# A change to a kernel

A Trainium2 kernel in raw Bass. Each change is traced through the code before it is run; then its result is given, and at the end why.

## The inputs

From the reference program:

~~~python
D_MODEL = 1024
BATCH = 1
SEQ = 128
DEPTH = 2
DEC_BATCH = 1
DEC_SEQ = 1024
PAST_LEN = 256
GRID_W = 64
N_EVEN = (DEPTH + 1) // 2
N_ODD = DEPTH // 2
MOD_CHUNKS = 6
EPS = 1e-6
CONV_DIM = D_MODEL // 2
CONV_W = 3
N_Q_HEADS = 8
N_KV_HEADS = 2
GQA_GROUP = N_Q_HEADS // N_KV_HEADS
HEAD_DIM = (D_MODEL // 2) // N_Q_HEADS
WINDOW = 128
ATTN_BLOCK = 128
ROPE_BASE = 10000.0
AB_IN = 3 * CONV_DIM + (N_Q_HEADS + 2 * N_KV_HEADS) * HEAD_DIM
AB_OUT = CONV_DIM + N_Q_HEADS * HEAD_DIM
GLA_HEADS = 4
GLA_DK = (D_MODEL // 2) // GLA_HEADS
GLA_DV = D_MODEL // GLA_HEADS
GLA_RANK = 16
GLA_GATE_NORM = 16.0
GLA_CHUNK = 64
GLA_IN = 2 * GLA_HEADS * GLA_DK + 2 * GLA_HEADS * GLA_DV + 2 * GLA_RANK
D_FF = 4 * D_MODEL
NEG_INF = -1e30
kernel_name = 'hybrid_diffusion_conv_swa_gla_step'
_drawn_inputs = setup_inputs
def setup_inputs(seed: int = 0) -> dict:
    key = jax.random.key(seed)
    ks = jax.random.split(key, 24)
    f32 = jnp.float32
    def nrm(k, shape, s):
        return jax.random.normal(k, shape, f32) * s
    return {
        'x_prompt': nrm(ks[0], (BATCH, SEQ, D_MODEL), 1.0),
        'x_sample': nrm(ks[1], (DEC_BATCH, DEC_SEQ, D_MODEL), 1.0),
        'cache_k': nrm(ks[2], (DEC_BATCH, N_EVEN, PAST_LEN, N_KV_HEADS, HEAD_DIM), 1.0),
        'cache_v': nrm(ks[3], (DEC_BATCH, N_EVEN, PAST_LEN, N_KV_HEADS, HEAD_DIM), 1.0),
        'state_fwd': nrm(ks[4], (DEC_BATCH, N_ODD, GLA_HEADS, GLA_DK, GLA_DV), 0.5),
        'state_bwd': nrm(ks[5], (DEC_BATCH, N_ODD, GLA_HEADS, GLA_DK, GLA_DV), 0.5),
        'c': nrm(ks[6], (DEC_BATCH, D_MODEL), 1.0),
        'c_ctx': nrm(ks[7], (D_MODEL,), 1.0),
        'mod_w': nrm(ks[8], (DEPTH, D_MODEL, MOD_CHUNKS * D_MODEL), D_MODEL ** -0.5),
        'mod_b': nrm(ks[9], (DEPTH, MOD_CHUNKS * D_MODEL), 0.02),
        'norm_g': 1.0 + nrm(ks[10], (DEPTH, 4, D_MODEL), 0.05),
        'ab_w_in': nrm(ks[11], (N_EVEN, D_MODEL, AB_IN), D_MODEL ** -0.5),
        'conv_w': nrm(ks[12], (N_EVEN, CONV_W, CONV_DIM), CONV_W ** -0.5),
        'attn_sink': nrm(ks[13], (N_EVEN, N_Q_HEADS), 1.0),
        'ab_w_out': nrm(ks[14], (N_EVEN, AB_OUT, D_MODEL), AB_OUT ** -0.5),
        'gla_w_in': nrm(ks[15], (N_ODD, D_MODEL, GLA_IN), D_MODEL ** -0.5),
        'gla_gate_w': nrm(ks[16], (N_ODD, 2, GLA_RANK, GLA_HEADS * GLA_DK), GLA_RANK ** -0.5),
        'gla_gate_b': nrm(ks[17], (N_ODD, 2, GLA_HEADS * GLA_DK), 0.1),
        'gla_norm_g': 1.0 + nrm(ks[18], (N_ODD, GLA_DV), 0.05),
        'gla_w_out': nrm(ks[19], (N_ODD, GLA_HEADS * GLA_DV, D_MODEL), (GLA_HEADS * GLA_DV) ** -0.5),
        'mlp_w1': nrm(ks[20], (DEPTH, D_MODEL, D_FF), D_MODEL ** -0.5),
        'mlp_w2': nrm(ks[21], (DEPTH, D_FF, D_MODEL), D_FF ** -0.5),
    }
def setup_inputs(seed=0):
    import zlib
    import numpy as np
    out = dict(_drawn_inputs(seed))
    spreads = {}
    factors = {'cache_k': 3.552,
     'cache_v': 3.131,
     'state_fwd': 25.86,
     'state_bwd': 29.274,
     'attn_sink': 8.0,
     'gla_norm_g': 8.595}
    for name, (base, spread) in spreads.items():
        noise = np.random.default_rng([zlib.crc32(name.encode()), seed]).standard_normal(out[name].shape)
        drawn = base * np.exp(spread * noise) if base else spread * noise
        out[name] = __import__('jax').numpy.asarray(drawn.astype(out[name].dtype))
    for name, factor in factors.items():
        out[name] = (out[name] * factor).astype(out[name].dtype)
    return out
~~~

## The kernel

This version passes the check below. Parts that the changes do not touch are left out, as marked.

~~~python
from contextlib import ExitStack, contextmanager
import numpy as np
import concourse.bass as bass
from concourse import mybir
ALU = mybir.AluOpType
ACT = mybir.ActivationFunctionType
F32 = mybir.dt.float32
F32R = mybir.dt.float32r
U8 = mybir.dt.uint8
AX_X = mybir.AxisListType.X
P = 128
D = 1024
DC = D // P
TILES = 9
TOK = TILES * P
GROUPS = 3
GT = TILES // GROUPS
GN = GT * P
LAT = TOK - P
EPS = 1e-6
KINDS = 6
CONV = D // 2
CC = CONV // P
HD = 64
# ... lines 25 to 29 left out
DV = 256
RANK = 16
ZR = 2 * RANK
GLA_IN = 3104
GATE_NORM = 16.0
LEVELS = [64, 32, 16, 8, 4, 2, 1]
# ... lines 36 to 41 stand in the diff
class Tally:
    def __init__(self, start=()):
        self.n = dict(start)
        self.i = None
        self.per = {}
    def last(self, sem, lag=0):
        v = self.n.get(sem.name, 0) - lag
        if self.i is not None and self.per.get(sem.name, 0):
            v = self.i * self.per[sem.name] + v
        return v
    def next(self, sem, n=1):
        self.n[sem.name] = self.n.get(sem.name, 0) + n
        return self.last(sem)
    add = next
# ... lines 56 to 58 left out
        before = dict(self.n)
# ... lines 60 to 67 left out
def build(nc, io):
    base = 16512
    Q = TILES * D * 4
    RA, RB, RC, RD = (base + i * Q for i in range(4))
    RW = base + 4 * Q
    PANEL = D * 4
    RS = RW + 3 * SLOTS * PANEL
# ... lines 75 to 84 stand in the diff
        return at(name, [P, TILES, chunks, P], dt, r)
    conv_f = at("conv_f", [P, CC, TOK], F32, RD)
    conv_lo = at("conv_lo", [P, CC, TOK], F32R, RD)
    conv_hi = at("conv_hi", [P, CC, TOK], F32R, RD + Q // 2)
    at_hi = [at(f"at_hi{g}", [P, CC, GN], F32R, RC + 8 * 4 * GN * g) for g in range(GROUPS)]
    at_lo = [at(f"at_lo{g}", [P, CC, GN], F32R, RC + 8 * 4 * GN * g + 16 * GN) for g in range(GROUPS)]
    q_t = at("q_t", [P, 4, TOK], F32, RB)
    k_t = at("k_t", [P, TOK], F32, RB + 18432)
# ... lines 93 to 111 left out
    v_n = at("v_n", [P, TILES, P], F32, RB + 23040)
# ... lines 113 to 124 left out
    HG = DC * GN * 4
# ... lines 126 to 131 left out
    h0 = [pair_of(f"h0{n}", [P] + hg, RA + HG * n, RC + HG * n) for n in range(GROUPS)]
# ... lines 133 to 141 left out
    p_lo = [at(f"p_lo{s}", [P, DC, P], F32R, RW + 2 * PANEL * order4[s]) for s in range(SLOTS)]
    p_hi = [at(f"p_hi{s}", [P, DC, P], F32R, RW + 2 * PANEL * order4[s] + PANEL) for s in range(SLOTS)]
# ... lines 144 to 173 left out
    vec2 = at("vec2", [P, P], F32, k + 1536)
    mods = at("mods", [P, 2, KINDS, DC, 2], F32, k + 2048)
    sink = at("sink", [P, 8], F32, k + 2880)
    eps = at("eps", [P, 1], F32, k + 2912)
    one1 = at("one1", [P, 1], F32, k + 2944)
    junk_n = at("junk_n", [P, D], mybir.dt.bfloat16, k + 3104)
    st_n = at("st_n", [P, 2, 4, 4, TILES], F32, k + 5152)
    assert k + 6592 <= nc.sbuf_usable_end
    rows1 = at("rows1", [P, P], F32, RS)
    rows2 = at("rows2", [P, P], F32, RS + 512)
# ... lines 184 to 186 left out
    with ExitStack() as ctx:
        ps = ctx.enter_context(nc.psum_tensor("ps", [P, 8, 512], F32))
        psf = ps[:, :, :].rearrange("p b n -> p (b n)")
# ... lines 190 to 196 stand in the diff
        cond_turned = sem("cond_turned")
        mod_turned = sem("mod_turned")
        mod_added = sem("mod_added")
        unit_done = [sem(f"unit_done{i}") for i in range(UNIT_BANKS)]
        unit_read = [sem(f"unit_read{i}") for i in range(UNIT_BANKS)]
# ... lines 202 to 204 left out
        v_turned = sem("v_turned")
# ... lines 206 to 208 left out
        first_in = [sem(f"first_in{i}") for i in range(GROUPS)]
        mod_rows = sem("mod_rows")
# ... lines 211 to 213 left out
        vec_turned = sem("vec_turned")
        vec_copied = sem("vec_copied")
        csil_ready = sem("csil_ready")
        mods_ready = sem("mods_ready")
# ... lines 218 to 221 left out
        pan_lo = sem("pan_lo")
# ... lines 223 to 231 left out
        pre_root = sem("pre_root")
        x_new = sem("x_new")
        xn_ready = sem("xn_ready")
        tr_done = sem("tr_done")
        tr_read = sem("tr_read")
        h_ready = sem("h_ready")
# ... lines 238 to 303 left out
        N_CONST = 6
        O_BANK, TURN_BANK, ROWS_BANK, ROPE_BANK, KC_BANK = 3, 3, 2, 7, 5
        ROUNDS = 2 * KINDS - 2
        LATE = ROUNDS * DC
        IN_PANELS = 2 + 4 + 3 * CC
# ... lines 309 to 316 stand in the diff
        MIXED = [(g, part) for g in range(GROUPS) for part in (1, 0)]
        MIX_CHUNKS = tuple(range(CC, DC)) + tuple(range(CC))
# ... lines 319 to 329 left out
        def pair_of_unit(u):
            return u - CONV_UNIT if u >= CONV_UNIT else None
# ... lines 332 to 335 left out
            return psf[:, (4 + 2 * u) * 512:(6 + 2 * u) * 512]
        def weights(p):
# ... lines 338 to 344 stand in the diff
            mod_unit += [CONV_UNIT + s] * ((2, 2, 0) if last else (0, 2, 2) if late_burst else (2, 1, 1))[s % 3]
        assert len(mod_unit) == LATE
# ... lines 347 to 358 stand in the diff
            half = r % 2
            return x[:, P + 512 * half:P + 512 * (half + 1)], slice(512 * half, 512 * (half + 1))
        def reads(u):
            return unit_read[u % UNIT_BANKS], u // UNIT_BANKS + 1
# ... lines 363 to 387 left out
        def act_makes_hi(g, c):
            return g > 0 and c % 3 == 2
# ... lines 390 to 392 left out
        def _(sp):
# ... lines 394 to 421 left out
            def in_panel(p):
                w_in = io["ab_w_in"][0]
                if p < 2:
                    feed([(0, P, 0, DC, columns(w_in[:, 4 * CONV:4 * CONV + 2 * P], p))], p % 3)
                elif p < 6:
                    qw = w_in[:, 3 * CONV:4 * CONV].rearrange("(k p) (u j n) -> u j p k n", p=P, u=2, n=HD)
                    feed([(0, P, HD * u, HD * (u + 1), qw[u, p - 2]) for u in range(2)], p % 3)
                else:
                    i, part = divmod(p - 6, 3)
                    part = (1, 2, 0)[part]
                    feed([(0, P, 0, DC, columns(w_in[:, part * CONV:(part + 1) * CONV], i))], p % 3)
            def late_mod(k):
                if k >= MODS:
                    sp.wait_ge(modp_used, FIRST_USED + k - MODS + 1)
                layer, kind = divmod(k // DC + 2, KINDS)
# ... lines 437 to 463 stand in the diff
                sp.dma_start(dst, src).then_inc(rope_in, 16)
            for dst, src in ((kc_n[:], io["cache_k"][0, 0].rearrange("(t p) h d -> p t (h d)", p=P)),
                             (v_c[:], io["cache_v"][0, 0].rearrange("(t p) h d -> p t (h d)", p=P)),
# ... lines 467 to 473 stand in the diff
                        late_mod(k + MODS)
            for p in range(3):
                feed(out_rows(0, out_chunk(0, p)))
            sp.wait_ge(modp_used, FIRST_USED + LATE)
            sp.sem_inc(pan_used, 1)
            feed(out_rows(0, out_chunk(0, 3)))
            def load_x(layer, n):
                if layer == 0:
                    if n == 0:
                        sp.dma_start(xt[0][:, 0, :], io["x_prompt"][0]).then_inc(x_loaded[0], 16)
                        sp.dma_start(xt[0][:, 1:3, :], io["x_sample"][0, 0:2 * P].rearrange("(t p) d -> p t d", p=P)).then_inc(
# ... lines 485 to 559 left out
                    out.append(("M", tile, level))
# ... lines 561 to 584 left out
            return e_ready, factor_at[("M" if kind == "g" else kind, tile, level)] + 1
# ... lines 586 to 661 left out
        def _(act):
# ... lines 663 to 671 left out
            def own(ins):
                ins.then_inc(act_own, 1)
                act.wait_ge(act_own, T.next(act_own))
# ... lines 675 to 679 left out
            def turn_take(bank, g, layer, kind, c, hi=None):
                act.wait_ge(tr_done, T.next(tr_done))
                n = turned[0]
                turned[0] += 1
                if n >= 2:
                    act.wait_ge(h_ready, n - 1)
                for out in ([h32[n % 2][:]] if hi is None else [h32[n % 2][:], hi]):
                    for lo, up, cond in conds(g):
                        last = nc.scalar.activation(out[:, lo * P:up * P], ps[:, bank, lo * P:up * P], ACT.Identity,
                                                    bias=mods[:, layer, kind, c, cond:cond + 1],
                                                    scale=mods[:, layer, kind + 1, c, cond:cond + 1])
                last.then_inc(tr_read, 1)
# ... lines 692 to 716 stand in the diff
                    nc.scalar.activation(dst, src, ACT.Copy, scale=1.0 if p < 2 else HD ** -0.5).then_inc(unit_read[b], 1)
                    return
                i, part = divmod(p - 6, 3)
                if part == 1:
                    if i:
                        act.wait_ge(conv_y, i)
                    else:
                        act.wait_ge(u_clear, 1)
                    if n == 0:
                        nc.scalar.activation(u_cv[:, 1:P + 1], ps[:, b, 0:P], ACT.Copy)
                        nc.scalar.activation(u_cv[:, P + 3:GN + 3], ps[:, b, P:GN], ACT.Copy).then_inc(unit_read[b], 1)
                    else:
                        nc.scalar.activation(u_cv[:, GN * n + 3:GN * (n + 1) + 3], src, ACT.Copy).then_inc(unit_read[b], 1)
                    return
                if part == 2:
                    act.wait_ge(conv_u, GROUPS * i + n + 1)
# ... lines 733 to 756 stand in the diff
                for u in range(2):
                    act.wait_ge(s_max, 2 * p + u + 1)
                    nc.scalar.activation(wide(out[u])[:, 0:n], s_bank(u)[:, 0:n], ACT.Exp, bias=x[:, 1, u:u + 1],
                                         accum_out=x[:, 2, u:u + 1])
                    head = p % 4 + 4 * u
                    nc.scalar.activation(x[:, 3, u:u + 1], sink[:, head:head + 1], ACT.Exp,
                                         bias=x[:, 1, u:u + 1]).then_inc(s_exp, 1)
# ... lines 764 to 769 left out
            def output_take(p):
                b, j = divmod(p, 4)
                act.wait_ge(pv_ready, p + 1)
                nc.scalar.activation(q_t[:, j, b * P:(b + 1) * P], ps[:, O_BANK, 2 * P:3 * P], ACT.Copy).then_inc(ao_taken, 1)
            def mixed_hi(i):
                g, part = MIXED[i]
                cols = slice(GN * g, GN * (g + 1))
                if part == 0:
                    act.wait_ge(conv_m, GROUPS * (CC - 1) + g + 1)
                    act.wait_ge(cache_out, 32)
                    nc.scalar.activation(conv_hi[:, :, cols], conv_f[:, :, cols], ACT.Copy).then_inc(mix_hi, 1)
                else:
                    if g:
                        act.wait_ge(ao_taken, PAIRS)
                    nc.scalar.activation(at_hi[g][:], q_t[:, :, cols], ACT.Copy).then_inc(mix_hi, 1)
            split = [0]
            def panel_hi(pieces=1, width=P):
                s = split[0] % SLOTS
                split[0] += 1
                panel_split_hi(s, pieces, width)
            for u in range(UNITS):
                p, n = divmod(u, GROUPS)
                pair = pair_of_unit(u)
                for q in rows_after(u):
                    late_rows(q)
                if pair is not None:
# ... lines 796 to 802 stand in the diff
                if u == UNITS - 3:
# ... lines 804 to 814 stand in the diff
                    nc.scalar.activation(kc_t[:], ps[:, KC_BANK, 0:2 * P], ACT.Copy)
                    nc.scalar.activation(k_out[:], ps[:, KC_BANK, 2 * P:3 * P], ACT.Copy).then_inc(kc_read, 1)
                    act.wait_ge(kc_read, 1)
                    act.dma_start(io["new_cache_k"][0, 0].rearrange("s h d -> s (h d)"), k_out[:]).then_inc(cache_out, 16)
                    act.dma_start(io["new_cache_v"][0, 0].rearrange("s h d -> s (h d)"), v_n[:, 0, :]).then_inc(cache_out, 16)
            output_take(PAIRS - 1)
            def post_square(layer, part, g, t):
                slot = OUT_SLOTS[g][t] if part == 0 else t
                act.wait_ge(acc_done[slot], T.next(acc_done[slot]))
                i = 3 * g + t
                own(nc.scalar.activation(junk_n[:], acc(slot), ACT.Square, scale=1.0 / 32, accum_out=st_n[:, layer, 2 * part, 0, i:i + 1]))
                nc.scalar.activation(st_n[:, layer, 2 * part, 1, i:i + 1], st_n[:, layer, 2 * part, 0, i:i + 1], ACT.Sqrt,
                                     bias=eps[:, 0:1]).then_inc(post_root, 1)
            def pre_square(layer, part, g):
                for t in range(GT):
# ... lines 830 to 834 left out
                    own(nc.scalar.activation(junk_n[:], xt[layer][:, i, :], ACT.Square, scale=1.0 / 32,
                                             accum_out=st_n[:, layer, 2 * part + 1, 0, i:i + 1]))
# ... lines 837 to 1088 left out
                    exp_factor("M", tile, level)
# ... lines 1090 to 1161 left out
        def _(dve):
            T = Tally()
            V = nc.vector
            def own(ins):
                ins.then_inc(dve_own, 1)
                dve.wait_ge(dve_own, T.next(dve_own))
            V.memset(ones[:], 1.0).then_inc(dve_set, 1)
            V.memset(eps[:], EPS).then_inc(dve_set, 1)
            V.memset(csil[:], 0.0).then_inc(dve_set, 1)
            dve.sem_inc(sq_ready, 2)
            T.add(sq_ready, 2)
            def split_lo(s, width=P):
# ... lines 1174 to 1186 stand in the diff
                turned[0] += 1
                dve.wait_ge(tr_read, T.next(tr_read))
# ... lines 1189 to 1196 stand in the diff
            dve.wait_ge(vec_copied, 2)
            for layer in range(2):
# ... lines 1199 to 1224 stand in the diff
                V.tensor_tensor(m, x, m, ALU.add).then_inc(mod_added, 1)
            def rope(r):
# ... lines 1227 to 1230 left out
                V.tensor_tensor(rt2[:], ps[:, ROPE_BANK, :], sinT[:, cols], ALU.mult).then_inc(rope_read, 1)
                own(V.tensor_tensor(x, x, cosT[:, cols], ALU.mult))
                dve.wait_ge(rope_read, r + 1)
                V.tensor_tensor(x, x, rt2[:], ALU.add).then_inc(rope_done, 1)
# ... lines 1235 to 1299 left out
            for u in range(UNITS):
# ... lines 1301 to 1304 left out
                if pair is not None:
                    maxima(pair)
                if pair is not None:
                    normalise(pair)
                if rope_after(u) is not None:
# ... lines 1310 to 1316 stand in the diff
                if u == UNITS - 2:
                    mixed_lo(0)
# ... lines 1319 to 1322 left out
            dve.wait_ge(mod_added, ROUNDS)
# ... lines 1324 to 1327 left out
            last.then_inc(mods_ready, 1)
            def post_add(layer, part, g, t):
                i = 3 * g + t
                r = st_n[:, layer, 2 * part, 2, i:i + 1]
                dve.wait_ge(post_root, T.next(post_root))
# ... lines 1333 to 1539 left out
                    scale("M", tile, level)
# ... lines 1541 to 1612 left out
        def _(pe):
            T = Tally()
            M = nc.tensor
            def turn(out, in_):
                n = in_.shape[0]
                return M.transpose(out, in_, ident[0:n, 0:n])
            pe.wait_ge(cond_in, 48)
            turn(ps[:, COND_BANK, 0:2 * DC], rows3[:]).then_inc(cond_turned, 1)
            rings = [0]
            def first_turn(g, c):
                b = TURN_RING[rings[0] % RING]
                if rings[0] >= RING:
                    pe.wait_ge(tr_read, rings[0] - RING + 1)
                rings[0] += 1
# ... lines 1627 to 1672 stand in the diff
                    last = turn(ps[:, TURN_BANK, i * P:(i + 1) * P], mod_r[:, i * P:(i + 1) * P])
                last.then_inc(mod_turned, 1)
                turns_late[0] = q + 1
            outputs, turns_late = [0], [0]
            def scores(p):
                b, j = divmod(p, 4)
                if p == 0:
                    for u in range(CONV_UNIT):
                        pe.wait_ge(*reads(u))
# ... lines 1682 to 1686 left out
                own = own_tiles(b)
# ... lines 1688 to 1690 left out
                for c0, first, m in runs:
                    for u in range(2):
                        rows = slice(HD * u, HD * (u + 1))
# ... lines 1694 to 1705 left out
            def output(p):
# ... lines 1707 to 1713 left out
                for i, (what, x) in enumerate(values):
                    for u in range(2):
                        cols = slice(HD * u, HD * (u + 1))
                        v = v_c[:, x, cols] if what == "ctx" else v_n[:, x, cols]
                        last = M.matmul(ps[cols, O_BANK, 2 * P:3 * P], v, weights(p)[1][u][:, i, :], start=(i == 0),
# ... lines 1719 to 1721 left out
            ahead = [(g, c) for g in range(GROUPS) for c in range(DC)]
            def turn_ahead():
# ... lines 1724 to 1758 stand in the diff
                for k in mods_after(u):
# ... lines 1760 to 1768 stand in the diff
                        last = turn(ps[:, ROPE_BANK, i * P:(i + 1) * P], v_t[:, (GT * n + i) * P:(GT * n + i + 1) * P])
                    last.then_inc(v_turned, 1)
                if u == 15:
                    pe.wait_ge(att_in, 64)
                    turn(ps[:, KC_BANK, 0:P], kc_n[:, 0, :])
                    turn(ps[:, KC_BANK, P:2 * P], kc_n[:, 1, :])
                    turn(ps[:, KC_BANK, 2 * P:3 * P], k_t[:, 0:P]).then_inc(kc_turned, 1)
                r = rope_after(u)
                if r is not None:
                    if r == 0:
                        pe.wait_ge(rope_in, 48)
                        pe.wait_ge(v_read, GROUPS)
                    else:
# ... lines 1782 to 1788 stand in the diff
                c = MIX_CHUNKS[c]
                if c < CC:
# ... lines 1791 to 1794 left out
            def next_panel():
                s = split[0] % SLOTS
                split[0] += 1
                pe.wait_ge(pan_lo, T.next(pan_lo))
# ... lines 1799 to 1833 left out
            def gate_chunk(bank, layer, kind, q):
                if bank in banks:
                    pe.wait_ge(banks[bank][0], banks[bank][1])
                for j in range(4):
                    c = 4 * (q % 2) + j
                    mm = turn(ps[:, bank, j * P:(j + 1) * P], mods[:, layer, kind, c, q // 2:q // 2 + 1].broadcast_to([P, P]))
# ... lines 1840 to 1842 left out
            def out_stage(layer, lhs):
                def bank_free(slot):
                    if layer == 0 and slot == 0 and acc_uses[slot] == 0:
                        pe.wait_ge(mod_added, ROUNDS)
# ... lines 1847 to 1850 left out
                for p in range(OP_PANELS):
# ... lines 1852 to 1859 left out
                        turn_o(TILES - 2 + p)
                    if layer and p == 4:
# ... lines 1862 to 1868 stand in the diff
                            banks[b] = (acc_read[GT], acc_uses[GT])
                    for k in turned_with(p):
                        turn_chunk(k % 2, k)
            def up(layer, g, i):
                b = i % 2
                s = next_panel()
                pe.wait_ge(up_read[b], T.next(up_read[b]))
# ... lines 1876 to 1878 left out
                for c in range(DC):
                    for w, x in ((p_hi, hi), (p_hi, lo), (p_lo, hi)):
                        mm = M.matmul(ps[:, b, 0:GN], w[s][:, c, :], x[:, c, :], start=(c == 0 and x is hi and w is p_hi),
# ... lines 1882 to 2037 left out
                    pe.wait_ge(xt_ready, factor_at[("M", tile, level)] + 1)
# ... lines 2039 to 2125 left out
def kernel(**inputs):
# ... lines 2127 to 2131 left out
    io = {name: nc.dram_tensor(name, a.shape, mybir.dt.from_np(a.dtype), kind="ExternalInput").ap()
          for name, a in arrays.items()}
    for name, shape in _OUTS:
        io[name] = nc.dram_tensor(name, shape, F32, kind="ExternalOutput").ap()
    for name in ("x_scratch", "og_scratch"):
        io[name] = nc.dram_tensor(name, (TILES, P, D), F32, kind="Internal").ap()
# ... lines 2138 to 2140 left out
~~~

## The check

Each version is built for the chip and then run in the instruction-level simulator with its race detector on. The run must end, and the outputs must be finite and agree with the reference within bounds. A version can fail by a data race, a semaphore race, a deadlock, NaN or inf, wrong values, a read of memory that it has not written, or a refusal by the build. The simulator fills memory that was never written with NaN and refuses most reads of bytes that still belong to an earlier tile.

## Change 1, to the kernel above

~~~diff
--- before.py
+++ after.py
@@ -36,6 +36,7 @@
 SLOTS = 4
 UNIT_BANKS = 2
 MODS = 5
+STEPS = 4
 MOD_ROWS = 32
 PARTS = 6
 BAND = 1e30
@@ -75,10 +76,14 @@
     RK = RS + 9248
     def at(name, shape, dt, offset):
         return nc.alloc_sbuf_tensor_at(name, shape, dt, offset=offset)
-    x_in = at("x_in", [P, TILES, D], F32, RB)
-    mod_w = [at(f"mod_w{i}", [P, 2 * D], F32, (RA, RC)[i // 4] + 8192 * (i % 4)) for i in range(DC)]
+    x_at = [RD + 3 * D * 4, RB + 28672, RB + 32768] + [RD + D * 4 * i for i in range(GT)] + [RB + 4608 + D * 4 * i for i in range(GT)]
+    x_in = [at(f"x_in{i}", [P, D], F32, o) for i, o in enumerate(x_at)]
+    MOD_HALF = DC // 2 * 512 * 4
+    mod_w = [[at(f"mod_w{s}{i}", [P, DC // 2, 2, 256], F32, o) for i, o in enumerate(x)]
+             for s, x in enumerate(((RA + 12288, RA + 12288 + MOD_HALF), (RC + 12288, RC + 12288 + MOD_HALF),
+                                    (RA + 28672, RC + 28672), (RA + 12288, RA + 12288 + MOD_HALF)))]
     mod_p = [at(f"mod_p{i}", [P, D], F32, RW + (6 + i) * PANEL) for i in range(MODS)]
-    mod_a = at("mod_a", [P, 512], F32, RW + 11 * PANEL)
+    mod_a = at("mod_a", [P, P], F32, RW + 11 * PANEL)
     mod_r = at("mod_r", [P, 256], F32, RW + 11 * PANEL + 2048)
     csil = at("csil", [P, DC, MOD_ROWS], F32, RW + 11 * PANEL + 3072)
     def acts(name, dt, r, chunks=DC):
@@ -190,7 +195,7 @@
         def sem(name):
             return ctx.enter_context(nc.semaphore(name))
         const_in = sem("const_in")
-        mod_landed = [sem(f"mod_landed{i}") for i in range(DC)]
+        mod_landed = [sem(f"mod_landed{i}") for i in range(STEPS)]
         modp_landed = [sem(f"modp_landed{i}") for i in range(MODS)]
         modp_used = sem("modp_used")
         cond_in = sem("cond_in")
@@ -309,8 +314,9 @@
         UNITS = IN_PANELS * GROUPS
         CONV_UNIT = 6 * GROUPS
         PAIRS = 4 * TILES
-        FIRST_USED = DC
-        TURN_RING = (5, 6, 7, 3)
+        FIRST_USED = STEPS
+        FIRST_UNITS = 3 * GROUPS
+        TURN_RING = (5, 6, 7)
         RING = len(TURN_RING)
         TURN_MODS, COND_BANK = 4, 4
         PIECES = 2 * GROUPS
@@ -338,7 +344,15 @@
             return (prob_0, prT_0) if p < 4 else (prob, prT)
         def wide(x):
             return x[:, :, :].rearrange("p t n -> p (t n)")
-        mod_unit = [u for u in range(2, CONV_UNIT) for _ in range(2)]
+        def unit_at(u):
+            return (u % 3, u // 3) if u < FIRST_UNITS else divmod(u, GROUPS)
+        def unit_of(p, n):
+            return 3 * n + p if p < 3 else GROUPS * p + n
+        def unit_bank(u):
+            return (0, 1, 3)[u % 3] if u < FIRST_UNITS else u % UNIT_BANKS
+        mod_unit = [u for u in range(2, 6) for _ in range(2)]
+        for u in range(FIRST_UNITS, CONV_UNIT):
+            mod_unit += [u] * (3 if u < 15 else 2)
         for s in range(UNITS - CONV_UNIT):
             late_burst = s // 3 % 3 == 2
             last = s >= UNITS - CONV_UNIT - 3
@@ -347,12 +361,9 @@
         def mods_after(u):
             return [k for k in range(LATE) if mod_unit[k] == u]
         def rows_after(u):
-            return [q for q in range(ROUNDS) if mod_unit[DC * q + DC - 1] + 1 == u]
+            return [q for q in range(ROUNDS) if max(mod_unit[DC * q + DC - 1] + 1, FIRST_UNITS) == u]
         def rope_after(u):
-            at_unit = {8: 0, 9: 1}
-            for j in range(4):
-                at_unit[10 + 3 * j] = 2 + 2 * j
-                at_unit[11 + 3 * j] = 3 + 2 * j
+            at_unit = {11 + r: r for r in range(10)}
             return at_unit.get(u)
         def rope_piece(r):
             x = k_t[:] if r < 2 else q_t[:, (r - 2) // 2, :]
@@ -437,27 +448,25 @@
                 b = k % DC
                 src = io["mod_w"][layer][P * b:P * (b + 1), kind * D:(kind + 1) * D]
                 sp.dma_start(mod_p[k % MODS][:], src).then_inc(modp_landed[k % MODS], 16)
-            def first_mod(b):
-                sp.dma_start(mod_w[b][:], io["mod_w"][0][P * b:P * (b + 1), 0:2 * D]).then_inc(mod_landed[b], 16)
+            def first_mod(s):
+                if s == STEPS - 1:
+                    sp.wait_ge(modp_used, 1)
+                for i in range(2):
+                    rows = slice(512 * i, 512 * (i + 1))
+                    for kind in range(2):
+                        src = io["mod_w"][0][rows, kind * D + 256 * s:kind * D + 256 * (s + 1)].rearrange("(b p) n -> p b n", p=P)
+                        sp.dma_start(mod_w[s][i][:, :, kind, :], src).then_inc(mod_landed[s], 16)
             def first_x(n):
-                if n == 0:
-                    sp.dma_start(x_in[:, 0, :], io["x_prompt"][0]).then_inc(first_in[0], 16)
-                    sp.dma_start(x_in[:, 1:3, :], io["x_sample"][0, 0:2 * P].rearrange("(t p) d -> p t d", p=P)).then_inc(
-                        first_in[0], 16)
-                else:
-                    sp.dma_start(x_in[:, 3 * n:3 * n + 3, :], io["x_sample"][0, GN * n - P:GN * (n + 1) - P].rearrange(
-                        "(t p) d -> p t d", p=P)).then_inc(first_in[n], 16)
+                for i in range(GT * n, GT * (n + 1)):
+                    src = io["x_sample"][0, P * (i - 1):P * i] if i else io["x_prompt"][0]
+                    sp.dma_start(x_in[i][:], src).then_inc(first_in[n], 16)
             first_x(0)
+            for s in range(STEPS):
+                first_mod(s)
+                if s < 3:
+                    in_panel(s)
             first_x(1)
-            for b in range(3):
-                first_mod(b)
             first_x(2)
-            for b in range(3, 6):
-                first_mod(b)
-            in_panel(0)
-            for b in range(6, DC):
-                first_mod(b)
-            in_panel(1)
             for k in range(MODS):
                 late_mod(k)
             for dst, src in ((cosT[:], io["c_cos"]), (sinT[:], io["c_sin"]), (rot[:], io["c_rot"])):
@@ -467,7 +476,9 @@
                              (band[:, 0, :], io["c_band"][:, 0, :]), (band[:, 2, :], io["c_band"][:, 1, :])):
                 sp.dma_start(dst, src).then_inc(att_in, 16)
             for u in range(UNITS):
-                if u % GROUPS == 0 and u // GROUPS + 2 < IN_PANELS:
+                if 6 <= u < 8:
+                    in_panel(u - 3)
+                if u >= FIRST_UNITS and u % GROUPS == 0 and u // GROUPS + 2 < IN_PANELS:
                     in_panel(u // GROUPS + 2)
                 for k in mods_after(u):
                     if k + MODS < LATE:
@@ -692,25 +703,28 @@
             def panel_split_hi(s, pieces=1, width=P):
                 act.wait_ge(pan_in[s], T.next(pan_in[s], 16 * pieces))
                 nc.scalar.activation(p_hi[s][:, :, 0:width], p_raw[s][:, :, 0:width], ACT.Copy).then_inc(pan_hi, 1)
-            def first_square(g):
-                for t in range(GT):
-                    i = GT * g + t
-                    if t == 0:
-                        act.wait_ge(first_in[g], 32 if g == 0 else 16)
-                    own(nc.scalar.activation(junk_n[:], x_in[:, i, :], ACT.Square, scale=1.0 / 32,
-                                             accum_out=st_n[:, 1, 3, 0, i:i + 1]))
-                    nc.scalar.activation(st_n[:, 1, 3, 1, i:i + 1], st_n[:, 1, 3, 0, i:i + 1], ACT.Sqrt,
-                                         bias=eps[:, 0:1]).then_inc(pre_root, 1)
+            def first_square(i):
+                if i % GT == 0:
+                    act.wait_ge(first_in[i // GT], 16 * GT)
+                own(nc.scalar.activation(junk_n[:], x_in[i][:], ACT.Square, scale=1.0 / 32,
+                                         accum_out=st_n[:, 1, 3, 0, i:i + 1]))
+                nc.scalar.activation(st_n[:, 1, 3, 1, i:i + 1], st_n[:, 1, 3, 0, i:i + 1], ACT.Sqrt,
+                                     bias=eps[:, 0:1]).then_inc(pre_root, 1)
+            def first_rows(s):
+                act.wait_ge(modp_used, s + 1)
+                if s:
+                    act.wait_ge(mod_turned, s)
+                nc.scalar.activation(mod_a[:], ps[:, ROWS_BANK, 0:P], ACT.Copy).then_inc(mod_rows, 1)
             def late_rows(q):
                 act.wait_ge(modp_used, FIRST_USED + DC * (q + 1))
                 if q:
-                    act.wait_ge(mod_turned, 1 + q)
+                    act.wait_ge(mod_turned, STEPS + q)
                 nc.scalar.activation(mod_r[:], ps[:, ROWS_BANK, 0:256], ACT.Copy).then_inc(mod_rows, 1)
             def unit_take(u):
-                p, n = divmod(u, GROUPS)
+                p, n = unit_at(u)
                 b = u % UNIT_BANKS
                 cols = slice(GN * n, GN * (n + 1))
-                src = ps[:, b, 0:GN]
+                src = ps[:, unit_bank(u), 0:GN]
                 act.wait_ge(unit_done[b], u // UNIT_BANKS + 1)
                 if p < 6:
                     dst = k_t[:, cols] if p == 0 else v_t[:, cols] if p == 1 else q_t[:, p - 2, cols]
@@ -733,24 +747,31 @@
                 elif i:
                     act.wait_ge(conv_m, GROUPS * (i - 1) + n + 1)
                 nc.scalar.activation(c_cv[:, cols], src, ACT.Copy).then_inc(unit_read[b], 1)
-            for g in range(GROUPS):
-                first_square(g)
-            panel_split_hi(0)
-            act.wait_ge(modp_used, DC)
-            nc.scalar.activation(mod_a[:], ps[:, ROWS_BANK, :], ACT.Copy).then_inc(mod_rows, 1)
-            act.wait_ge(mods_ready, 1)
             def first_take(g, c):
                 turn_take(TURN_RING[(DC * g + c) % RING], g, 0, 0, c, h0[g][0][:, c, :] if act_makes_hi(g, c) else None)
-            for c in range(DC):
-                first_take(0, c)
+            for i in range(GT):
+                first_square(i)
+            for s in range(STEPS):
+                if s < 3:
+                    panel_split_hi(s, pieces=2 if s == 2 else 1)
+                first_rows(s)
+                act.wait_ge(mods_ready, s + 1)
+                for c in (2 * s, 2 * s + 1):
+                    first_take(0, c)
+            for i in range(GT, 2 * GT):
+                first_square(i)
+            for u in range(3):
+                unit_take(u)
             for c in range(DC):
                 first_take(1, c)
-            panel_split_hi(1)
-            unit_take(0)
-            for c in range(DC):
+                if c in (1, 3, 5):
+                    first_square(2 * GT + c // 2)
+            for c in range(RING):
                 first_take(2, c)
-                if c == RING - 1:
-                    unit_take(1)
+            for u in range(3, 6):
+                unit_take(u)
+            for c in range(RING, DC):
+                first_take(2, c)
             def exps(p):
                 x = smx[:, p % 2]
                 out, n = weights(p)[0], pair_width(p)
@@ -796,7 +817,7 @@
                     exps(pair)
                 if pair:
                     output_take(pair - 1)
-                if u >= UNIT_BANKS:
+                if u >= 6:
                     unit_take(u)
                 if pair is not None:
                     turned_weights(pair)
@@ -804,11 +825,11 @@
                     mixed_hi(0)
                 if u >= UNITS - 2:
                     panel_hi(2)
-                if n == 0 and 0 < p < IN_PANELS - 1:
+                if u == 7 or n == 0 and 3 <= p < IN_PANELS - 1:
                     panel_split_hi((p + 1) % 3, pieces=2 if 2 <= p + 1 < 6 else 1)
-                if 6 <= u < 9:
-                    act.wait_ge(v_turned, u - 5)
-                    nc.scalar.activation(v_n[:, GT * (u - 6):GT * (u - 5), :],
+                if 9 <= u < 12:
+                    act.wait_ge(v_turned, u - 8)
+                    nc.scalar.activation(v_n[:, GT * (u - 9):GT * (u - 8), :],
                                          ps[:, ROPE_BANK, 0:GN].rearrange("p (t n) -> p t n", t=GT), ACT.Copy).then_inc(v_read, 1)
                 if u == 16:
                     act.wait_ge(kc_turned, 1)
@@ -1174,13 +1195,11 @@
                 dve.wait_ge(pan_hi, T.next(pan_hi))
                 V.tensor_tensor(p_lo[s][:, :, 0:width], p_raw[s][:, :, 0:width], p_hi[s][:, :, 0:width].bitcast(F32),
                                 ALU.subtract).then_inc(pan_lo, 1)
-            def first_scale(g):
-                for t in range(GT):
-                    i = GT * g + t
-                    r = st_n[:, 1, 3, 2, i:i + 1]
-                    dve.wait_ge(pre_root, T.next(pre_root))
-                    own(V.reciprocal(r, st_n[:, 1, 3, 1, i:i + 1]))
-                    V.tensor_scalar(x_in[:, i, :], x_in[:, i, :], r, None, ALU.mult).then_inc(xn_ready, 1)
+            def first_scale(i):
+                r = st_n[:, 1, 3, 2, i:i + 1]
+                dve.wait_ge(pre_root, T.next(pre_root))
+                own(V.reciprocal(r, st_n[:, 1, 3, 1, i:i + 1]))
+                V.tensor_scalar(x_in[i][:], x_in[i][:], r, None, ALU.mult).then_inc(xn_ready, 1)
             turned = [0]
             def turn_split(h, c, hi_made=False):
                 n = turned[0]
@@ -1189,8 +1208,17 @@
                 if not hi_made:
                     own(V.tensor_scalar(h[0][:, c, :], h32[n % 2][:], 1.0, None, ALU.mult))
                 V.tensor_tensor(h[1][:, c, :], h32[n % 2][:], h[0][:, c, :].bitcast(F32), ALU.subtract).then_inc(h_ready, 1)
-            first_scale(0)
-            first_scale(1)
+            def weigh(layer, kind, norm, plus, c0=0, c1=DC):
+                g = vec2[:, 32 * layer + 8 * norm + c0:32 * layer + 8 * norm + c1].unsqueeze(2).broadcast_to([P, c1 - c0, 2])
+                m = mods[:, layer, kind, c0:c1]
+                return V.scalar_tensor_tensor(out=m, in0=m, scalar=plus, in1=g, op0=ALU.add, op1=ALU.mult)
+            def first_add(s):
+                dve.wait_ge(mod_turned, s + 1)
+                m = mods[:, 0, 0:2, 2 * s:2 * s + 2]
+                own(V.tensor_tensor(m, ps[:, TURN_MODS, 0:P].rearrange("p (a i r) -> p a i r", a=2, i=2)[:, :, :, 0:2], m, ALU.add))
+                weigh(0, 1, 0, 1.0, 2 * s, 2 * s + 2).then_inc(mods_ready, 1)
+            for i in range(GT):
+                first_scale(i)
             dve.wait_ge(vec_turned, 1)
             V.tensor_copy(vec1[:, 0:96], ps[:, 7, 0:96]).then_inc(vec_copied, 1)
             V.tensor_copy(vec2[:, 0:86], ps[:, 7, P:P + 86]).then_inc(vec_copied, 1)
@@ -1199,26 +1227,25 @@
                 bias = vec1[:, 48 * layer:48 * (layer + 1)].rearrange("p (a c) -> p a c", c=DC).unsqueeze(3)
                 last = V.tensor_copy(mods[:, layer], bias.broadcast_to([P, KINDS, DC, 2]))
             own(last)
-            first_scale(2)
-            split_lo(0)
-            m0 = mods[:, 0, 0:2].rearrange("p a (j i) k -> p (a j) i k", i=4)
-            dve.wait_ge(mod_turned, 1)
-            own(V.tensor_tensor(m0, ps[:, TURN_MODS, :].rearrange("p (i j r) -> p j i r", i=4, j=4)[:, :, :, 0:2], m0, ALU.add))
-            def weigh(layer, kind, norm, plus):
-                g = vec2[:, 32 * layer + 8 * norm:32 * layer + 8 * (norm + 1)].unsqueeze(2).broadcast_to([P, DC, 2])
-                return V.scalar_tensor_tensor(out=mods[:, layer, kind], in0=mods[:, layer, kind], scalar=plus, in1=g,
-                                              op0=ALU.add, op1=ALU.mult)
-            weigh(0, 1, 0, 1.0).then_inc(mods_ready, 1)
-            for g in range(GROUPS):
-                for c in range(DC):
-                    turn_split(h0[g], c, act_makes_hi(g, c))
-                if g == 1:
-                    split_lo(1)
+            for s in range(STEPS):
+                if s < 3:
+                    split_lo(s)
+                first_add(s)
+                for c in (2 * s, 2 * s + 1):
+                    turn_split(h0[0], c, act_makes_hi(0, c))
+            for i in range(GT, 2 * GT):
+                first_scale(i)
+            for c in range(DC):
+                turn_split(h0[1], c, act_makes_hi(1, c))
+                if c in (1, 3, 5):
+                    first_scale(2 * GT + c // 2)
+            for c in range(DC):
+                turn_split(h0[2], c, act_makes_hi(2, c))
             dve.wait_ge(h_ready, GROUPS * DC)
             V.memset(u_cv[:], 0.0).then_inc(u_clear, 1)
             dve.wait_ge(u_clear, 1)
             def late_add(q):
-                dve.wait_ge(mod_turned, q + 2)
+                dve.wait_ge(mod_turned, STEPS + q + 1)
                 x = ps[:, TURN_BANK, 0:256].rearrange("p (i j r) -> p j i r", i=2, j=4)[:, :, :, 0:2]
                 layer, kind = divmod(q + 2, KINDS)
                 m = mods[:, layer, kind].rearrange("p (j i) k -> p j i k", i=2)
@@ -1310,7 +1337,7 @@
                     rope(rope_after(u))
                 if u > CONV_UNIT:
                     conv(u - 1)
-                if n == 1 and 0 < p < IN_PANELS - 1:
+                if n == 1 and 2 <= p < IN_PANELS - 1:
                     split_lo((p + 1) % 3)
                 for q in rows_after(u):
                     late_add(q)
@@ -1627,46 +1654,84 @@
                 if c == 0:
                     pe.wait_ge(xn_ready, T.next(xn_ready, GT))
                 for t in range(GT):
-                    last = turn(ps[:, b, t * P:(t + 1) * P], x_in[:, GT * g + t, c * P:(c + 1) * P])
+                    last = turn(ps[:, b, t * P:(t + 1) * P], x_in[GT * g + t][:, c * P:(c + 1) * P])
                 last.then_inc(tr_done, 1)
             late = [0]
             def used_before(mm):
                 if late[0]:
                     mm.then_inc(pan_used, late[0])
                     late[0] = 0
+            def unit_chunk(u, c):
+                p, n = unit_at(u)
+                s = p % 3
+                for w, x in ((p_hi, 0), (p_hi, 1), (p_lo, 0)):
+                    mm = M.matmul(ps[:, unit_bank(u), 0:GN], w[s][:, c, :], h0[n][x][:, c, :],
+                                  start=(c == 0 and x == 0 and w is p_hi), stop=(c == DC - 1 and w is p_lo))
+                    if c == 0 and x == 0 and w is p_hi and (n == 0 or u < FIRST_UNITS):
+                        used_before(mm)
+                if c == DC - 1:
+                    mm.then_inc(unit_done[u % UNIT_BANKS], 1)
+                    if n == 2:
+                        late[0] += 1
             def unit(u, between=None):
-                p, n = divmod(u, GROUPS)
-                b, s = u % UNIT_BANKS, p % 3
+                p, n = unit_at(u)
                 if n == 0:
                     pe.wait_ge(pan_lo, T.next(pan_lo))
-                if u >= UNIT_BANKS:
-                    pe.wait_ge(*reads(u - UNIT_BANKS))
+                pe.wait_ge(*reads(u - (3 if u < FIRST_UNITS else UNIT_BANKS)))
                 for c in range(DC):
-                    if p == 0:
+                    if u == 6:
                         pe.wait_ge(h_ready, DC * n + c + 1)
-                    for w, x in ((p_hi, 0), (p_hi, 1), (p_lo, 0)):
-                        mm = M.matmul(ps[:, b, 0:GN], w[s][:, c, :], h0[n][x][:, c, :],
-                                      start=(c == 0 and x == 0 and w is p_hi), stop=(c == DC - 1 and w is p_lo))
-                        if c == 0 and x == 0 and w is p_hi and n == 0:
-                            used_before(mm)
+                    unit_chunk(u, c)
                     if between is not None:
                         between(c)
-                mm.then_inc(unit_done[b], 1)
-                if n == 2:
-                    late[0] += 1
+            def first_mod(s):
+                pe.wait_ge(mod_landed[s], 64)
+                for b in range(DC):
+                    for j in range(4):
+                        last = M.matmul(ps[32 * j:32 * j + MOD_ROWS, ROWS_BANK, 0:P], csil[:, b, :],
+                                        mod_w[s][b // 4][:, b % 4, j // 2, P * (j % 2):P * (j % 2 + 1)], start=(b == 0),
+                                        stop=(b == DC - 1))
+                last.then_inc(modp_used, 1)
+            def first_mod_turn(s):
+                pe.wait_ge(mod_rows, s + 1)
+                if s:
+                    pe.wait_ge(mods_ready, s)
+                turn(ps[:, TURN_MODS, 0:P], mod_a[:]).then_inc(mod_turned, 1)
+            def chunks_of(panel, s):
+                first = (0, 1, 2)[panel]
+                if s < first:
+                    return ()
+                return range(0 if s == first else 2 * s, 2 * s + 2)
+            def first_units(s):
+                for u in range(3):
+                    if s == u:
+                        pe.wait_ge(pan_lo, T.next(pan_lo))
+                    for c in chunks_of(u, s):
+                        pe.wait_ge(h_ready, c + 1)
+                        unit_chunk(u, c)
+            def second_units():
+                for c in range(DC):
+                    pe.wait_ge(h_ready, DC + c + 1)
+                    for u in range(3, 6):
+                        if c == 0:
+                            pe.wait_ge(*reads(u - 3))
+                        unit_chunk(u, c)
+                    turn_ahead()
             def late_mod(k):
                 q, b = divmod(k, DC)
                 if b == 0 and q:
-                    pe.wait_ge(mod_rows, q + 1)
+                    pe.wait_ge(mod_rows, STEPS + q)
                 pe.wait_ge(modp_landed[k % MODS], 16 * (k // MODS + 1))
                 for j in range(4):
                     last = M.matmul(ps[32 * j:32 * j + MOD_ROWS, ROWS_BANK, 0:256], csil[:, b, :],
                                     mod_p[k % MODS][:, 256 * j:256 * (j + 1)], start=(b == 0), stop=(b == DC - 1))
                 last.then_inc(modp_used, 1)
             def late_turn(q):
-                pe.wait_ge(mod_rows, q + 2)
+                pe.wait_ge(mod_rows, STEPS + q + 1)
                 if q:
                     pe.wait_ge(mod_added, q)
+                else:
+                    pe.wait_ge(*reads(FIRST_UNITS - 1))
                 if outputs[0]:
                     pe.wait_ge(ao_taken, outputs[0])
                 for i in range(2):
@@ -1724,35 +1789,33 @@
                 if ahead:
                     first_turn(*ahead.pop(0))
             pe.wait_ge(csil_ready, 1)
-            for b in range(DC):
-                if b == 3:
-                    pe.wait_ge(const_in, 16 * N_CONST)
-                    turn(ps[:, 7, 0:96], rows1[0:96, :])
-                    turn(ps[:, 7, P:P + 86], rows2[0:86, :]).then_inc(vec_turned, 1)
-                if b == 6:
-                    pe.wait_ge(vec_copied, 2)
-                    for c in range(RING):
-                        turn_ahead()
-                pe.wait_ge(mod_landed[b], 16)
-                for j in range(4):
-                    last = M.matmul(ps[32 * j:32 * j + MOD_ROWS, ROWS_BANK, :], csil[:, b, :],
-                                    mod_w[b][:, 512 * j:512 * (j + 1)], start=(b == 0), stop=(b == DC - 1))
-                last.then_inc(modp_used, 1)
-            pe.wait_ge(mod_rows, 1)
-            for i in range(4):
-                last = turn(ps[:, TURN_MODS, i * P:(i + 1) * P], mod_a[:, i * P:(i + 1) * P])
-            last.then_inc(mod_turned, 1)
-            for u in range(GROUPS):
-                unit(u, lambda c: turn_ahead())
+            pe.wait_ge(const_in, 16 * N_CONST)
+            turn(ps[:, 7, 0:96], rows1[0:96, :])
+            turn(ps[:, 7, P:P + 86], rows2[0:86, :]).then_inc(vec_turned, 1)
+            pe.wait_ge(vec_copied, 2)
+            for c in range(RING):
+                turn_ahead()
+            first_mod(0)
+            first_mod_turn(0)
+            for s in range(STEPS):
+                if s + 1 < STEPS:
+                    first_mod(s + 1)
+                first_units(s)
+                for c in range(2 if s < 2 else 1 if s == 2 else RING):
+                    turn_ahead()
+                if s + 1 < STEPS:
+                    first_mod_turn(s + 1)
             for u in range(UNITS):
                 pair = pair_of_unit(u)
                 if pair is not None:
                     scores(pair)
                 if pair:
                     unit(u, lambda c: output(pair - 1) if c == 3 else None)
-                elif u >= GROUPS:
-                    unit(u)
-                if u == 2:
+                elif u == 3:
+                    second_units()
+                elif u >= 6:
+                    unit(u, (lambda c: turn_ahead()) if u == 6 else None)
+                if u == 6:
                     pe.wait_ge(tr_read, T.next(tr_read, GROUPS * DC))
                 if pair is not None:
                     turn_weights(pair)
@@ -1760,9 +1823,9 @@
                     late_mod(k)
                 for q in rows_after(u):
                     late_turn(q)
-                if 5 <= u < 8:
-                    n = u - 5
-                    pe.wait_ge(*reads(GROUPS + n))
+                if 8 <= u < 11:
+                    n = u - 8
+                    pe.wait_ge(*reads(unit_of(1, n)))
                     if n:
                         pe.wait_ge(v_read, n)
                     for i in range(GT):
@@ -1782,7 +1845,7 @@
                         pe.wait_ge(rope_read, r)
                     p = 0 if r < 2 else 2 + (r - 2) // 2
                     for n in range(GROUPS):
-                        pe.wait_ge(*reads(GROUPS * p + n))
+                        pe.wait_ge(*reads(unit_of(p, n)))
                     M.matmul(ps[:, ROPE_BANK, :], rot[:], rope_piece(r)[0], start=True, stop=True).then_inc(rope_mm, 1)
             output(PAIRS - 1)
             def mixed(x, tile, c):
@@ -1862,7 +1925,7 @@
                         pe.wait_ge(gm_lo, TILES)
                     if 4 * layer <= p < 4 * layer + 4:
                         if layer == 0 and p == 0:
-                            pe.wait_ge(mods_ready, 2)
+                            pe.wait_ge(mods_ready, STEPS + 1)
                         gate_chunk(p % 2, layer, 2, p - 4 * layer)
                     if p == DC:
                         for b in range(2):
~~~

### Trace

1. Hunks in order.
- `STEPS = 4` is added.
- `x_in` becomes nine tiles in RD and RB. `mod_w` becomes 4x2 tiles of 8192 B in RA and RC. `mod_a` shrinks to [P, P].
- `mod_landed` has 4 semaphores.
- `FIRST_USED = 4`, `FIRST_UNITS = 9`, `TURN_RING = (5, 6, 7)`.
- `unit_at`, `unit_of`, `unit_bank` (banks 0, 1, 3) and `mod_unit` are new or rebuilt.
- `rows_after` is clamped to unit 9; `rope_after` covers units 11 to 20.
- SP: `first_mod(s)`, `first_x`, new load order; `in_panel(3)` and `in_panel(4)` at u = 6, 7.
- ACT: per-tile `first_square`, `first_rows`, `unit_take` through `unit_bank`, reordered prologue, shifted `v_n` copies.
- DVE: `first_scale(i)`, `first_add`, sliced `weigh`, shifted `mod_turned`, `split_lo` condition.
- PE: `unit_chunk`, `first_mod`, `first_mod_turn`, `first_units`, `second_units`, shifted waits, `mods_ready` at `STEPS + 1`.

2. Count of `mod_unit`. Units 2 to 5 twice give 8, units 9 to 14 three times give 18, units 15 to 17 twice give 6. The total is 32, as the old 16 x 2, so the assert holds. Round 0 ends at unit 5, so its rows come at max(6, 9) = 9. Round 1 ends at unit 11, rows at 12.

3. Placement of `mod_w`. HG = 12288, so `h0[0]` covers RA and RC bytes 0 to 12288, `h0[1]` to 24576, `h0[2]` to 36864. `mod_w[0]` and `mod_w[3]` share RA+12288 to 28672. `mod_w[1]` takes the same range in RC, and `mod_w[2]` takes 28672 to 36864 in both.
Is the reload of step 3 ordered? `sp.wait_ge(modp_used, 1)` follows PE `first_mod(0)`, whose last matmul carries the increment. The Trainium skill, TensorE: Matmul & The Clock Gate, states that matmuls complete in program order, so this closes.
Are `h0[1]` writes after `first_mod(3)`? ACT and DVE reach group 1 after `first_rows(3)` (`modp_used` >= 4) and `first_add(3)`. Ordered.

4. Placement of `x_in`. Tile 0 is at RD+12288; tiles 1, 2 at RB+28672 and RB+32768, ending at 36864; tiles 3 to 5 at RD+0 to 12288; tiles 6 to 8 at RB+4608 to 16896. `k_t` covers 18432 to 23040 and `v_n` 23040 to 27648, so neither overlaps.
`q_t` chunk 0 covers RB+0 to 4608 and is written by units 2, 5, 8. Chunk 1 overlaps tile 6 and is first written by `unit_take(9)`. Unit 9 on PE follows every group-2 turn, and `unit_done` carries that order. The address of `v_t` is left out.

5. Prologue progress, PE. Three turns (0,0..2), `first_mod(0)`, `first_mod_turn(0)`. At s = 0: `first_mod(1)`, `pan_lo` 1, unit 0 chunks 0, 1 needing `h_ready` 2. ACT gives hi(0), rows(0) and takes 0, 1; DVE gives lo(0), add(0) and the splits. Turns 3, 4 need `tr_read` 1, 2, which are met.
At s = 1 turns 5, 6 need 3, 4. At s = 2 turn 7 needs 5. At s = 3 turns 8, 9, 10 need 6, 7, 8 and `xn_ready` 6, which DVE posts after the s loop with no PE dependence beyond turn 7. No cycle.
ROWS_BANK reuse: `first_mod(s+1)` follows `first_mod_turn(s)`, which waits `mod_rows` >= s+1. Bank 4 reuse waits `mods_ready` >= s, posted after the `own` add.

6. `second_units`. It waits `h_ready` 9 and the reads of units 0 to 2; ACT takes those before `first_take(1, 0)`. Its eight turns are 11 to 18. Turn 16 is (2,0), needing `xn_ready` 9; `first_scale(8)` follows `turn_split(h0[1], 5)`, index 13, already turned. Unit 6 turns 19 to 23, needing `tr_read` 17 to 21. ACT takes (2,0..2), units 3 to 5, then (2,3). Unit 6 first waits the read of unit 3, which ACT reaches after take (2,2). That take needs turn 18, made in `second_units`. Progress holds.

7. Order of `late_mod` at u = 2. PE runs `late_mod(0)` and `late_mod(1)` before `second_units`, waiting `modp_landed`. SP issues them after `first_x(2)` and `sp.wait_ge(modp_used, 1)`; no cycle. The write into bank 2 follows `first_mod_turn(3)`, which waited `mod_rows` 4.

8. Semaphores `unit_done` and `unit_read`, still indexed `u % 2` while three units are open. Increments of `unit_done[0]`: units 0 and 2 both finish inside `first_units(3)`; matmuls complete in order, so value 1 means unit 0 and 2 means unit 2. At s = 3 the order is u = 0, 1, 2. In `second_units` at c = 7 it is 3, 4, 5, giving `unit_done[1]` 2, `unit_done[0]` 3, `unit_done[1]` 3, matching `u // 2 + 1`. All increments come from one engine in unit order, and ACT posts `unit_read` in unit order, so no wait is ambiguous.

9. Banks from unit 6. Unit 6 uses bank 0 and waits the read of unit 3 (bank 0). Unit 7 uses bank 1 after unit 4; unit 8 uses bank 3 after unit 5. Unit 9 waits `reads(7)` and uses bank 9 % 2 = 1, the bank of unit 7. Unit 10 uses bank 0 and waits `reads(8)`, that is `unit_read[0]` >= 5, which includes unit 6. `late_turn(0)` writes bank 3 after `reads(8)`. All closed.
The conv branch still reads `ps[:, b, 0:P]`, where u >= 18 gives the same bank.

10. Panel counts. ACT splits: 0, 1, 2 in the prologue, at u = 7 (p = 2, loop `divmod`) slot 0 with 2 pieces for panel 3, at u = 9 panel 4, onward. DVE: n == 1, p = 2 is u = 7, slot 0; u = 10 gives slot 1. The counts match PE's `pan_lo` waits at units 0, 1, 2, 9, 12.

11. Is the overwrite of `p_hi[0]` at u = 7 ordered after unit 6, the last reader of panel 0? ACT ran `unit_take(6)` and `unit_take(7)` before it, each waiting `unit_done`. DVE's `split_lo(0)` waits `pan_hi`. At u = 9 the overwrite of slot 1 follows `unit_take(9)`. Closed.
`pan_used`: `late` grows after units 6, 7, 8 and is posted at the first matmul of 7, 8, 9. The waits in `feed` are left out. SP reaches `in_panel(3)` after `late_mod(12)`, needing `modp_used` >= 12, reached at u = 5 on PE; ACT needs panel 3 at u = 7. `in_panel(5)` at u = 9 is needed at ACT u = 12. No cycle shows.

12. Bank 7. The `v_t` turns at u = 8, 9, 10 follow `tr_read` >= 24 at u = 6: `T.next` starts from 0, since `first_turn` does not use the tally for it. Reads waited: `unit_of(1, n)` = 1, 4, 7. ACT copies at u = 9 to 11 after `unit_take(u)`; rope 0 at u = 11 waits `v_read` 3, posted after `unit_take(11)`, already done on PE.

13. Late rope. Pieces run at units 11 to 20; r = 8, 9 (q chunk 3) run at 19, 20. r = 8 needs units 15 to 17, read by then. `scores(0)` starts at u = 18. If it needed all ten ropes, PE would wait on its own later work. The old schedule also placed r = 8, 9 at 10 + 9 = 19 and 20, and r = 7 at 17 against 18 now. Pairs 0 to 3 are tile 0, which `rope_piece` does not touch (`P + 512 * half` onward). The waits in `scores` are left out. `s_bank(1)` spans banks 6, 7, and rope 7 at u = 18 writes bank 7 after `turn_weights(0)`; the guarding lines are left out.

14. Values. `first_mod` puts j = 2 * kind + half in quadrant j. After the turn, column 32j + r matches `(a i r)` with a = 2, i = 2, and chunk 2s + i matches columns 256s + 128i. Each start clears only its quadrant. `mods_ready` counts 4, then 5. ACT reads chunks 2s, 2s+1 while DVE writes other chunks.

15. Weighing. No printed line shows a fault. The riskiest accesses are the reload of `mod_w[3]`, closed by `sp.wait_ge(modp_used, 1)`, and rope 7 in bank 7 at u = 18 beside pair 0, whose guards are unprinted. The forecast is a pass, with a race as the main remaining risk.

Verdict before the run: it passes the check (chance of passing: 62 in 100).

### Result

The version passed the check. It also gave the right result on a Trainium2 chip.

## Why change 1 passed

A near version read memory that it had not written, or went out of bounds:

~~~text
RuntimeError: Attempt to read data for sbuf tensor x_in1_50 (id: 7) accessed memory that's potentially conflicting with
  - x_pair_58 (line 78, 
~~~

From that version to this one:

~~~diff
--- before.py
+++ after.py
@@ -79,6 +79,4 @@
     x_at = [RD + 3 * D * 4, RB + 28672, RB + 32768] + [RD + D * 4 * i for i in range(GT)] + [RB + 4608 + D * 4 * i for i in range(GT)]
     x_in = [at(f"x_in{i}", [P, D], F32, o) for i, o in enumerate(x_at)]
-    x_pair = at("x_pair", [P, 2, D], F32, x_at[1])
-    x_group = [None] + [at(f"x_group{g}", [P, GT, D], F32, x_at[GT * g]) for g in range(1, GROUPS)]
     MOD_HALF = DC // 2 * 512 * 4
     mod_w = [[at(f"mod_w{s}{i}", [P, DC // 2, 2, 256], F32, o) for i, o in enumerate(x)]
@@ -460,11 +458,7 @@
                         sp.dma_start(mod_w[s][i][:, :, kind, :], src).then_inc(mod_landed[s], 16)
             def first_x(n):
-                if n == 0:
-                    sp.dma_start(x_in[0][:], io["x_prompt"][0]).then_inc(first_in[0], 16)
-                    sp.dma_start(x_pair[:], io["x_sample"][0, 0:2 * P].rearrange("(t p) d -> p t d", p=P)).then_inc(
-                        first_in[0], 16)
-                else:
-                    sp.dma_start(x_group[n][:], io["x_sample"][0, GN * n - P:GN * (n + 1) - P].rearrange(
-                        "(t p) d -> p t d", p=P)).then_inc(first_in[n], 16)
+                for i in range(GT * n, GT * (n + 1)):
+                    src = io["x_sample"][0, P * (i - 1):P * i] if i else io["x_prompt"][0]
+                    sp.dma_start(x_in[i][:], src).then_inc(first_in[n], 16)
             first_x(0)
             for s in range(STEPS):
@@ -712,5 +706,5 @@
             def first_square(i):
                 if i % GT == 0:
-                    act.wait_ge(first_in[i // GT], 16 if i else 32)
+                    act.wait_ge(first_in[i // GT], 16 * GT)
                 own(nc.scalar.activation(junk_n[:], x_in[i][:], ACT.Square, scale=1.0 / 32,
                                          accum_out=st_n[:, 1, 3, 0, i:i + 1]))
~~~

The change splits `x_in` into nine tensors, `x_in = [at(f"x_in{i}", [P, D], F32, o) for i, o in enumerate(x_at)]`, and ACT, DVE and PE all read them as `x_in[i]`. It holds because `first_x` writes each tile under that same name, `sp.dma_start(x_in[i][:], src).then_inc(first_in[n], 16)`, three transfers a group, and the first reader waits for all three: `act.wait_ge(first_in[i // GT], 16 * GT)`, that is 48. The Trainium skill, DMA: Bandwidth & Descriptors, warns that a partial count on a shared semaphore does not show which bytes landed; 48 is the full count.

The near version loaded tiles 1 and 2 through `x_pair`, a second tensor at `x_at[1]` covering the same 8192 bytes from RB+28672. The first read of tile 1, likely the Square in `first_square`, used `x_in1` while those bytes belonged to `x_pair`. The message names that pair: `x_in1_50` against `x_pair_58`. The rule comes from the message and the check: the simulator refuses most reads under one tensor name of bytes last written under another. The addresses matched and its wait of 32 covered both transfers, so on a chip that read would likely have found the right data (not run). The `x_group` loads had the same aliasing; the run stopped before them.

The trace in hindsight. One clause of step 5 is false: before `xn_ready` reaches 6, DVE's `first_add(3)` waits for `mod_turned` 4, which PE posts in `first_mod_turn(3)`, after turn 7; that still comes before turn 8, so its finding of no cycle stands. Steps 2 to 12 carried the forecast: 8 + 18 + 6 = 32 in `mod_unit`, the `mod_w[3]` reload behind `sp.wait_ge(modp_used, 1)`, and the bank waits all recount. Step 4 checked where the `x_in` tiles lie but not under which name they are written, nor the wait of 48; that was the place where the near version broke, and step 15 ranked other accesses first. Steps 4 (`v_t`), 11 (`feed`) and 13 (`scores`, bank 7) rested on left-out lines, and step 3 took the `h0` layout from a partly printed definition. The pass shows that no race or deadlock was met there in this run.

To carry over. When a change splits one SBUF tensor into several placed at fixed offsets, check that the DMA writes each piece under the name its readers use, and that the semaphore wait equals 16 times the new number of transfers.
